# Rescheduling one block kernel: output-projection PSUM banks, depthwise-conv tap interleaving, rotary-angle placement, and the residual and chunk-tail order

A Trainium2 kernel in raw Bass, reviewed for correctness before it was run.

## The reference

~~~python
import math
import jax, jax.numpy as jnp
from jax import lax
import numpy as np
D_MODEL = 1024
BATCH = 1
SEQ = 2048
DEPTH = 1
CHUNK = 64
PLE_DIM = 256
CONV_DIM = 512
CONV_WIDTH = 31
N_HEADS = 8
N_KV_HEADS = 2
HEAD_DIM = 64
ATTN_DIM = N_HEADS * HEAD_DIM
KV_DIM = N_KV_HEADS * HEAD_DIM
GROUP = N_HEADS // N_KV_HEADS
WINDOW = 128
WINDOW_CHUNKS = WINDOW // CHUNK
ROPE_THETA = 10000.0
D_FF = 2816
FFN_CONV_WIDTH = 3
N_BRANCHES = 2
EPS = 1e-6
IN_DIM = 2 * CONV_DIM + ATTN_DIM + 2 * KV_DIM + N_BRANCHES * D_MODEL
kernel_name = "hybrid_conformer_swa_sink_gated_block"
def rms_norm(x, g):
    xf = x.astype(jnp.float32)
    y = xf * lax.rsqrt(jnp.mean(xf * xf, axis=-1, keepdims=True) + EPS)
    return (y * g.astype(jnp.float32)).astype(x.dtype)
def layer_norm(x, g, b):
    xf = x.astype(jnp.float32)
    mu = jnp.mean(xf, axis=-1, keepdims=True)
    var = jnp.mean(jnp.square(xf - mu), axis=-1, keepdims=True)
    y = (xf - mu) * lax.rsqrt(var + EPS)
    return (y * g.astype(jnp.float32) + b.astype(jnp.float32)).astype(x.dtype)
def causal_depthwise_conv(x, w, b):
    K, C = w.shape
    y = lax.conv_general_dilated(
        x, w[:, None, :].astype(x.dtype), window_strides=(1,), padding=[(K - 1, 0)],
        dimension_numbers=('NWC', 'WIO', 'NWC'), feature_group_count=C)
    return y + b.astype(x.dtype)
def apply_rope(t, positions):
    half = HEAD_DIM // 2
    inv_freq = ROPE_THETA ** (-jnp.arange(half, dtype=jnp.float32) / half)
    ang = positions.astype(jnp.float32)[..., None] * inv_freq
    cos = jnp.cos(ang)[:, :, None, :]
    sin = jnp.sin(ang)[:, :, None, :]
    tf = t.astype(jnp.float32)
    t1, t2 = tf[..., :half], tf[..., half:]
    return jnp.concatenate([t1 * cos - t2 * sin, t2 * cos + t1 * sin], axis=-1).astype(t.dtype)
def sliding_window_sink_attention(q, k, v, sinks):
    B, S = q.shape[0], q.shape[1]
    nc = S // CHUNK
    qc = q.reshape(B, nc, CHUNK, N_KV_HEADS, GROUP, HEAD_DIM)
    kc = k.reshape(B, nc, CHUNK, N_KV_HEADS, HEAD_DIM)
    vc = v.reshape(B, nc, CHUNK, N_KV_HEADS, HEAD_DIM)
    def band(t):
        pad = jnp.zeros_like(t[:, :WINDOW_CHUNKS - 1])
        tp = jnp.concatenate([pad, t], axis=1)
        return jnp.concatenate([tp[:, j:j + nc] for j in range(WINDOW_CHUNKS)], axis=2)
    kb, vb = band(kc), band(vc)
    scale = HEAD_DIM ** -0.5
    scores = jnp.einsum('bnqhgd,bnkhd->bnhgqk', qc, kb,
                        preferred_element_type=jnp.float32) * scale
    key_chunk = (jnp.arange(nc)[:, None] - (WINDOW_CHUNKS - 1)
                 + jnp.arange(WINDOW)[None, :] // CHUNK)
    valid = (key_chunk >= 0)[None, :, None, None, None, :]
    scores = jnp.where(valid, scores, -jnp.inf)
    sink = sinks.astype(jnp.float32).reshape(1, 1, N_KV_HEADS, GROUP, 1, 1)
    m = jnp.maximum(jnp.max(scores, axis=-1, keepdims=True), sink)
    pr = jnp.exp(scores - m)
    denom = jnp.sum(pr, axis=-1, keepdims=True) + jnp.exp(sink - m)
    pr = (pr / denom).astype(v.dtype)
    out = jnp.einsum('bnhgqk,bnkhd->bnqhgd', pr, vb)
    return out.reshape(B, S, ATTN_DIM)
def _normal(k, shape, scale):
    return jax.random.normal(k, shape, jnp.float32) * scale
def setup_inputs(seed: int = 0) -> dict:
    key = jax.random.key(seed)
    ks = jax.random.split(key, 24)
    L, D = DEPTH, D_MODEL
    gain = lambda k, n: 1.0 + _normal(k, (L, n), 0.05)
    return {
        "x": _normal(ks[0], (BATCH, SEQ, D), 1.0),
        "p": _normal(ks[1], (DEPTH, BATCH, SEQ, PLE_DIM), 1.0),
        "positions": (jnp.arange(SEQ, dtype=jnp.int32)[None, :]
                      + jax.random.randint(ks[2], (BATCH, 1), 0, 1024, dtype=jnp.int32)),
        "g_pre_mix": gain(ks[3], D),
        "w_in": _normal(ks[4], (L, D, IN_DIM), D ** -0.5),
        "conv_dw_w": _normal(ks[5], (L, CONV_WIDTH, CONV_DIM), CONV_WIDTH ** -0.5),
        "conv_dw_b": _normal(ks[6], (L, CONV_DIM), 0.02),
        "conv_ln_g": gain(ks[7], CONV_DIM),
        "conv_ln_b": _normal(ks[8], (L, CONV_DIM), 0.02),
        "w_conv_out": _normal(ks[9], (L, CONV_DIM, D), CONV_DIM ** -0.5),
        "attn_sinks": _normal(ks[10], (L, N_HEADS), 1.0),
        "w_attn_out": _normal(ks[11], (L, ATTN_DIM, D), ATTN_DIM ** -0.5),
        "w_out": _normal(ks[12], (L, D, D), D ** -0.5),
        "g_post_mix": gain(ks[13], D),
        "g_pre_ffn": gain(ks[14], D),
        "w_up": _normal(ks[15], (L, D, 2 * D_FF), D ** -0.5),
        "ffn_dw_w": _normal(ks[16], (L, FFN_CONV_WIDTH, D_FF), FFN_CONV_WIDTH ** -0.5),
        "ffn_dw_b": _normal(ks[17], (L, D_FF), 0.02),
        "w_down": _normal(ks[18], (L, D_FF, D), D_FF ** -0.5),
        "g_post_ffn": gain(ks[19], D),
        "w_ple": _normal(ks[20], (L, PLE_DIM, D), PLE_DIM ** -0.5),
        "w_ple_gate": _normal(ks[21], (L, D, D), D ** -0.5),
    }
def reference(x, p, positions, g_pre_mix, w_in, conv_dw_w, conv_dw_b, conv_ln_g, conv_ln_b,
              w_conv_out, attn_sinks, w_attn_out, w_out, g_post_mix, g_pre_ffn, w_up,
              ffn_dw_w, ffn_dw_b, w_down, g_post_ffn, w_ple, w_ple_gate):
    B, S, D = x.shape
    h = x
    split_at = [2 * CONV_DIM, 2 * CONV_DIM + ATTN_DIM, 2 * CONV_DIM + ATTN_DIM + KV_DIM,
                2 * CONV_DIM + ATTN_DIM + 2 * KV_DIM]
    for i in range(DEPTH):
        u = rms_norm(h, g_pre_mix[i])
        z = u @ w_in[i]
        z_glu, q, k, v, z_gate = jnp.split(z, split_at, axis=-1)
        a, b = jnp.split(z_glu, 2, axis=-1)
        c = a * jax.nn.sigmoid(b)
        c = causal_depthwise_conv(c, conv_dw_w[i], conv_dw_b[i])
        c = jax.nn.silu(layer_norm(c, conv_ln_g[i], conv_ln_b[i]))
        y_conv = c @ w_conv_out[i]
        q = apply_rope(q.reshape(B, S, N_HEADS, HEAD_DIM), positions)
        k = apply_rope(k.reshape(B, S, N_KV_HEADS, HEAD_DIM), positions)
        v = v.reshape(B, S, N_KV_HEADS, HEAD_DIM)
        y_attn = sliding_window_sink_attention(q, k, v, attn_sinks[i]) @ w_attn_out[i]
        gates = jax.nn.sigmoid(z_gate).reshape(B, S, N_BRANCHES, D)
        y = gates[:, :, 0, :] * y_conv + gates[:, :, 1, :] * y_attn
        h = h + rms_norm(y @ w_out[i], g_post_mix[i])
        u = rms_norm(h, g_pre_ffn[i])
        gate, val = jnp.split(u @ w_up[i], 2, axis=-1)
        gate = causal_depthwise_conv(gate, ffn_dw_w[i], ffn_dw_b[i])
        f = (jax.nn.gelu(gate, approximate=True) * val) @ w_down[i]
        h = h + rms_norm(f, g_post_ffn[i])
        h = h + (p[i] @ w_ple[i]) * jax.nn.sigmoid(h @ w_ple_gate[i])
    return h
_drawn_inputs = setup_inputs
def setup_inputs(seed=0):
    import zlib
    import numpy as np
    out = dict(_drawn_inputs(seed))
    spreads = {}
    factors = {'conv_ln_b': 3.695, 'attn_sinks': 8.0, 'ffn_dw_b': 5.066}
    for name, (base, spread) in spreads.items():
        noise = np.random.default_rng([zlib.crc32(name.encode()), seed]).standard_normal(out[name].shape)
        drawn = base * np.exp(spread * noise) if base else spread * noise
        out[name] = __import__('jax').numpy.asarray(drawn.astype(out[name].dtype))
    for name, factor in factors.items():
        out[name] = (out[name] * factor).astype(out[name].dtype)
    return out
~~~

## The kernel before

This version passed the check below.

Parts that the change does not touch are left out, as marked.

~~~python
from contextlib import ExitStack
import numpy as np
import concourse.bass as bass
from concourse import mybir
F32 = mybir.dt.float32
F32R = mybir.dt.float32r
I32 = mybir.dt.int32
ALU = mybir.AluOpType
ACT = mybir.ActivationFunctionType
AX = mybir.AxisListType
ds = bass.ds
P = 128
D = 1024
SEQ = 2048
T = 512
CHUNKS = SEQ // T
TT = T // P
KD_ = D // P
CONV = 512
NC = CONV // P
TAPS = 31
HALO = TAPS - 1
EARLY = 15
LATE = TAPS - EARLY
TAPS_A, TAPS_B = 6, 10
HEADS = 8
HD = 64
PAIRS = HEADS // 2
CH = 64
SUB = T // CH
FF = 2816
NF = FF // P
F1 = 16
F2 = NF - F1
PLE = 256
NP = PLE // P
EPS = 1e-6
SCALE = HD ** -0.5
SLOTS = 2
B_GLU = 0
B_QKV = B_GLU + 2 * NC
B_GA = B_QKV + PAIRS + 2
B_MRG = B_GA + KD_
B_WO = B_MRG + 2 * KD_
# ... lines 45 to 48 left out
B_WP = B_DN2 + F2 * KD_ // 8
B_PG = B_WP + NP * KD_ // 8
NB = B_PG + KD_
assert NB == 122 and all(b % 2 == 0 for b in (B_QKV, B_GA, B_MRG, B_WO, B_UP1, B_DN1, B_UP2, B_DN2, B_WP, B_PG, NB))
COLS = {}
# ... lines 54 to 59 left out
NCOL = sum(w for _, w in COLS.values())
N_X, N_LN, N_POST, N_PRE, N_PF = range(5)
NORMS = 5
Q_LN, Q_POST, Q_PRE, Q_PF = 0, NC, NC + KD_, NC + 2 * KD_
NQ = NC + 3 * KD_
TWO_PI = 2 * np.pi
# ... lines 66 to 68 left out
MAGIC = 1.5 * 2 ** 23
PI_IN = 3.1415925
def build_kernel(nc, x, p, positions, weights, columns, identity, out):
    with ExitStack() as ctx:
# ... lines 73 to 81 left out
        K = 1024
# ... lines 83 to 156 left out
        s_sinke = sb("s_sinke", [P, 2, PAIRS], F32)
        s_den = sb("s_den", [P, 2, PAIRS], F32)
        s_rec = sb("s_rec", [P, 2, PAIRS], F32)
        ps = ctx.enter_context(nc.psum_tensor("ps", [P, 8, T], F32))
        SMALL, BC = 6, 7
        XT_BANK = 2
        QK_BANK = 2, 3, 0, 1, 4
        V_BANK = 5
        GA_BANK = 2
        SC = 0
        PV = 6
        GB_BANK, CV_BANK, AT_BANK = (0, 2), (1, 3), (4, 5)
        WO_BANK = 0, 1, 2, 3, 4, 5, 0, 1
        DN1_BANK = 4
        DN2_BANK = 4, 5, 0, 1
        PLE_BANK = 2, 3, 4, 5, 0, 1, 2, 3
        PG_BANK = 4, 5, 0, 1, 2, 3, 4, 5
        OT_BANK = 6, 7, 0, 1
        def column(name, i=0):
            first, n = COLS[name]
            return col[:, ds(first + i, 1)] if not isinstance(i, int) else col[:, first + i:first + i + 1]
        def column_range(name):
            first, n = COLS[name]
            return col[:, first:first + n]
        def four(ap):
            return ap.rearrange("p (t n) -> p t n", t=TT)
        def sem(name):
            return ctx.enter_context(nc.semaphore(name))
# ... lines 185 to 216 left out
        SETUPS = 7
        block = ctx.enter_context(nc.Block())
        @block.sync
        def _(sp):
            sp.dma_start(col[:, :], columns).then_inc(const_loaded, 16)
            sp.dma_start(ident[:, :], identity).then_inc(const_loaded, 16)
            def load_x(token):
                sp.dma_start(x_rows[:, :, :], x[ds(token, T), :].rearrange("(t p) d -> p t d", p=P)).then_inc(x_loaded, 16)
                sp.dma_start(pos_i[:, :], positions[0:1, ds(token, T)].broadcast_to([P, T])).then_inc(pos_loaded, 16)
            load_x(0)
            with sp.Fori(0, CHUNKS) as c:
                def load_blocks(first, count):
                    with sp.Fori(0, count // 2) as i:
                        for par in range(2):
                            sp.wait_ge(w_lo_ready, c * NB + 2 * i + (first + par + 1))
                            sp.dma_start(w_stage[:, par].rearrange("p k n -> p (k n)"),
                                         weights[2 * i + (first + par)]).then_inc(w_loaded[par], 16)
                load_blocks(0, B_UP1)
                sp.wait_ge(c_lo, c * NC + NC)
                sp.dma_start(p_rows[:, :, :], p[ds(c * T, T), :].rearrange("(t p) d -> p t d", p=P)).then_inc(p_loaded, 16)
                load_blocks(B_UP1, NB - B_UP1)
                load_x(((c + 1) & (CHUNKS - 1)) * T)
# ... lines 239 to 247 left out
        def _(act):
# ... lines 249 to 256 left out
            act.wait_ge(setup, SETUPS)
            def x_square(c, t):
                if t == 0:
                    act.wait_ge(x_loaded, c * 16 + 16)
                copy(junk[:, :], x_rows[:, t], ACT.Square, accum_out=x_ss[:, t:t + 1]).then_inc(x_squared, 1)
                act.wait_ge(x_squared, c * TT + t + 1)
            def root(src, count):
                copy(n_root[:, :], src, ACT.Sqrt, bias=column("eps"), scale=1.0 / count).then_inc(root_ready, 1)
            for t in range(TT):
                x_square(0, t)
            root(x_ss[:, :], D)
            with act.Fori(0, CHUNKS) as c:
# ... lines 269 to 274 left out
                def done(b):
                    act.wait_ge(block_done, c * NB + b + (1 + SLOTS))
                def square(q, src, slot):
                    act.wait_ge(ss_added, c * NQ + q + 1)
                    copy(sq[:, slot], src, ACT.Square).then_inc(sq_ready, 1)
                split(0, 0)
                split(0, 1)
# ... lines 282 to 295 left out
                act.wait_ge(trig_ready, c * 2 + 1)
                copy(sin_t[:, :], trig[:, 0], ACT.Sin, scale=column("sin_sign")).then_inc(trig_done, 1)
                act.wait_ge(trig_ready, c * 2 + 2)
                copy(cos_t[:, :], trig[:, 1], ACT.Sin).then_inc(trig_done, 1)
# ... lines 300 to 302 left out
                for j in range(NC):
                    if j >= 2:
                        split(B_GLU // 2 + j + 1, 0)
                    done(B_GLU + max(2 * j + 1, 3))
                    act.wait_ge(glu_done, c * NC + j + 1)
                    copy(glu_sg[:, j % 2], ps[:, 2 * j + 1], ACT.Sigmoid).then_inc(glu_sig, 1)
                    if j >= 2:
                        split(B_GLU // 2 + j + 1, 1)
# ... lines 311 to 372 left out
                def gate_b_tile(i, n):
                    act.wait_ge(merged, c * KD_ + 2 * i + (n + 1))
                    copy(gate_b[:, n], ps[:, GB_BANK[n]], ACT.Sigmoid).then_inc(gate_b_ready, 1)
                def centred_square(j):
                    act.wait_ge(ln_centred, c * NC + j + 1)
# ... lines 378 to 389 left out
                for j in range(NC):
                    act.wait_ge(ln_scaled, c * NC + j + 1)
                    if j >= 2:
                        act.wait_ge(c_lo, c * NC + j - 1)
                    copy(silu_c[:, j % 2], conv_acc[:, j], ACT.Silu, bias=column("ln_b", j)).then_inc(silu_ready, 1)
                    act.wait_ge(silu_ready, c * NC + j + 1)
                    copy(ca_hi[:, j], silu_c[:, j % 2], ACT.Copy).then_inc(c_hi, 1)
# ... lines 397 to 417 left out
                def out_projection(j):
                    done(B_WO + max(j, 3))
                    square(Q_POST + j, ps[:, WO_BANK[j]], j % 2)
                    copy(acc[:, j], ps[:, WO_BANK[j]], ACT.Copy).then_inc(y2_out, 1)
                for b in range(2, 6):
                    split_block(B_WO + b)
                act.wait_ge(merged, c * KD_ + (KD_ + 2))
                out_projection(0)
                out_projection(1)
# ... lines 427 to 438 left out
                def mid_tiles(i):
                    for n in range(2):
                        act.wait_ge(ss_added, c * NQ + Q_PRE + 2 * i + (n + 1))
                        act.wait_ge(h_mid, c * KD_ + 2 * i + (n + 1))
                        copy(y_hi[:, 2 * i + n], h[:, 2 * i + n], ACT.Identity, bias=0.0,
                             scale=column("g_pre_ffn", 2 * i + n)).then_inc(u2_hi, 1)
                        copy(sq[:, n], h[:, 2 * i + n], ACT.Square).then_inc(sq_ready, 1)
                with act.Fori(0, 2) as i:
# ... lines 447 to 457 left out
                def up(i, n, first_block, first_tile, splits=True):
# ... lines 459 to 462 left out
                    copy(g_conv[:, n], g_in[:, n, 0:T], ACT.Identity, bias=column("ffn_b", 2 * i + (first_tile + n)),
                         scale=column("ffn_w", 6 * i + 3 * (first_tile + n))).then_inc(tap0_ready, 1)
                    if splits:
                        split(first_block // 2 + 2 * i + (n + 1), 1)
# ... lines 467 to 484 left out
                for k in range(NP):
                    act.wait_ge(pt_done, c * NP + k + 1)
                    copy(f_hi[:, F1 - NP + k], ps[:, PV + k], ACT.Copy).then_inc(p_hi, 1)
                with act.Fori(0, F2 // 2) as i:
                    for n in range(2):
                        up(i, n, B_UP2, F1)
# ... lines 491 to 496 left out
                    square(Q_PF + j, acc[:, j], j % 2)
                act.wait_ge(ssum_done, c * (NORMS - 1) + 4)
                root(ps[:, SMALL, 0:TT], D)
                for j in range(6):
                    if j == 0:
                        split(B_WP // 2 + 1, 0)
                    done(B_WP + j // 4)
                    copy(ple[:, j], ps[:, PLE_BANK[j]], ACT.Copy).then_inc(ple_out, 1)
                def h3_tiles(i):
                    for n in range(2):
                        act.wait_ge(h3_mid, c * KD_ + 2 * i + (n + 1))
                        copy(y_hi[:, 2 * i + n], h[:, 2 * i + n], ACT.Copy).then_inc(h3_hi, 1)
                split(B_PG // 2, 1)
                with act.Fori(0, 2) as i:
                    h3_tiles(i)
                split(B_PG // 2 + 1, 0)
                h3_tiles(2)
                split(B_PG // 2 + 1, 1)
                h3_tiles(3)
                for j in range(6, KD_):
                    copy(ple[:, j], ps[:, PLE_BANK[j]], ACT.Copy).then_inc(ple_out, 1)
                def ple_gate(j):
                    done(B_PG + max(j, 3))
                    act.wait_ge(out_ready, c * KD_ + j + 1)
                    copy(ple_sg[:, j % 2], ps[:, PG_BANK[j]], ACT.Sigmoid).then_inc(ple_sig, 1)
                def out_rows(f):
                    act.wait_ge(ot_done, c * KD_ + f + 1)
                    copy(ple[:, f], ps[:, OT_BANK[f % 4]], ACT.Copy).then_inc(os_out, 1)
                    act.wait_ge(os_out, c * KD_ + f + 5)
                    act.dma_start(out[ds(c * T, T), P * f:P * f + P].rearrange("(t p) d -> p t d", p=P),
                                  four(ple[:, f])).then_inc(out_stored, 16)
                split(B_PG // 2 + 2, 0)
                split(B_PG // 2 + 2, 1)
                ple_gate(0)
                ple_gate(1)
                split(B_PG // 2 + 3, 0)
                ple_gate(2)
                ple_gate(3)
                split(B_PG // 2 + 3, 1)
                ple_gate(4)
                out_rows(0)
                ple_gate(5)
                out_rows(1)
                ple_gate(6)
                out_rows(2)
                out_rows(3)
                ple_gate(7)
                for t in range(TT):
                    x_square(c + 1, t)
                    out_rows(4 + t)
                root(x_ss[:, :], D)
            act.wait_ge(out_stored, (CHUNKS + 1) * 16 * KD_)
        @block.tensor
        def _(pe):
            pe.sem_inc(block_done, SLOTS)
            pe.wait_ge(const_loaded, 32)
            pe.wait_ge(setup, SETUPS)
            with pe.Fori(0, CHUNKS) as c:
                def ready(b):
                    pe.wait_ge(w_lo_ready, c * NB + b + (1 + SLOTS))
                def product(bank, par, kk, hi, lo, start, stop):
                    nc.tensor.matmul(bank, w_hi[:, par, kk], hi, start=start, stop=False)
                    nc.tensor.matmul(bank, w_hi[:, par, kk], lo, start=False, stop=False)
                    return nc.tensor.matmul(bank, w_lo[:, par, kk], hi, start=False, stop=stop)
                def full_block(b, par, bank, hi, lo, between=None):
                    ready(b)
                    for k in range(8):
                        if k == 4 and between is not None:
                            between()
                        last = product(ps[:, bank], par, k, hi[:, k], lo[:, k], k == 0, k == 7)
                    last.then_inc(block_done, 1)
                def four_by_tile(b, banks, hi, lo, hi_there, lo_there):
                    for k in range(8):
                        if k % 2 == 0:
                            ready(b + k // 2)
                        pe.wait_ge(hi_there, c * KD_ + (k + 1))
                        par, first = k // 2 % 2, k % 2 * 4
                        for o in range(4):
                            nc.tensor.matmul(ps[:, banks[o]], w_hi[:, par, first + o], hi[:, k], start=(k == 0), stop=False)
# ... lines 576 to 606 left out
                for j in range(PAIRS + 1):
                    glu_tile = QK_BANK[j] // 2
                    pe.wait_ge(glu_done, c * NC + (glu_tile + 3))
                    full_block(B_QKV + j, j % 2, QK_BANK[j], u_hi, u_lo)
                ready(B_QKV + PAIRS + 1)
# ... lines 612 to 661 left out
                def attention_outs(i, b, par):
                    ready(b)
                    for n in range(2):
                        pe.wait_ge(merged, c * KD_ + 2 * i + (n + 1))
                        for k in range(NC):
                            last = product(ps[:, AT_BANK[n]], par, NC * n + k, ca_hi[:, NC + k], ca_lo[:, NC + k],
                                           k == 0, k == NC - 1)
                    last.then_inc(block_done, 1)
                def conv_outs(i, b, par):
                    ready(b)
                    pe.wait_ge(merged, c * KD_ + 2 * i + 2)
                    for k in range(NC):
                        pe.wait_ge(c_lo, c * NC + (k + 1))
# ... lines 675 to 685 left out
                token_sums(N_LN, Q_LN + NC)
                pe.wait_ge(gate_b_ready, c * KD_ + 1)
                full_block(B_MRG + 3, 1, GB_BANK[0], u_hi, u_lo, between=lambda: spread(N_LN))
                conv_outs(0, B_MRG + 4, 0)
                pe.wait_ge(gate_b_ready, c * KD_ + 2)
                full_block(B_MRG + 5, 1, GB_BANK[1], u_hi, u_lo)
                attention_outs(1, B_MRG + 6, 0)
                conv_outs(1, B_MRG + 7, 1)
                with pe.Fori(2, KD_ // 2) as i:
                    for n in range(2):
                        pe.wait_ge(gate_b_ready, c * KD_ + 2 * i + (n - 1))
                        full_block(B_MRG + 4 * i + n, n, GB_BANK[n], u_hi, u_lo)
                    attention_outs(i, B_MRG + 4 * i + 2, 0)
                    conv_outs(i, B_MRG + 4 * i + 3, 1)
                pe.wait_ge(merged, c * KD_ + (KD_ + 0))
                pe.wait_ge(part_a_ready, c * KD_ + KD_)
                four_by_tile(B_WO, WO_BANK[0:4], y_hi, y_lo, y_hi_ready, y_lo_ready)
                pe.wait_ge(merged, c * KD_ + (KD_ + 2))
                for j in range(4, KD_):
                    if j >= 6:
                        pe.wait_ge(y2_out, c * KD_ + (j - 6 + 1 + 4))
                    full_block(B_WO + j, j % 2, WO_BANK[j], y_hi, y_lo)
                token_sums(N_POST, Q_POST + KD_)
                spread(N_POST)
                pe.wait_ge(y2_out, c * KD_ + (KD_ + 4))
                four_by_tile(B_UP1, (0, 1, 2, 3), y_hi, y_lo, u2_hi, u2_lo)
                token_sums(N_PRE, Q_PRE + KD_)
                full_block(B_UP1 + 4, 0, 4, y_hi, y_lo, between=lambda: spread(N_PRE))
                full_block(B_UP1 + 5, 1, 5, y_hi, y_lo)
                def up_pair(i, n, first_block, first_tile):
                    pe.wait_ge(val_read, c * NF + 2 * i + (first_tile + n + 1))
                    for half in range(2):
                        full_block(first_block + 4 * i + 2 * n + half, half, 2 * n + half, y_hi, y_lo)
                up_pair(1, 1, B_UP1, 0)
                with pe.Fori(2, F1 // 2) as i:
                    for n in range(2):
                        up_pair(i, n, B_UP1, 0)
                with pe.Fori(0, KD_ // 2) as i:
                    for n in range(2):
                        pe.wait_ge(d1_out, c * KD_ + 2 * i + (n + 1))
# ... lines 726 to 800 left out
        def _(dve):
            V = nc.vector
# ... lines 803 to 807 left out
            V.memset(v_even[:, :, :], 0.0).then_inc(setup, 1)
            V.memset(conv_halo[:, :, :], 0.0).then_inc(setup, 1)
            V.memset(ffn_halo[:, :, :], 0.0).then_inc(setup, 1)
            V.memset(s_den[:, :, :], 0.0).then_inc(setup, 1)
            dve.wait_ge(const_loaded, 32)
            dve.wait_ge(setup, SETUPS)
            def norm(c, n, src, count):
                at = (c * NORMS + n) * 6
                dve.wait_ge(root_ready, c * NORMS + (n + 1))
                V.tensor_scalar(n_var[:, :], src, 1.0 / count, EPS, ALU.mult, ALU.add).then_inc(norm_step, 1)
                V.reciprocal(n_r[:, :], n_root[:, :]).then_inc(norm_step, 1)
                dve.wait_ge(norm_step, at + 2)
# ... lines 820 to 827 left out
                V.tensor_tensor(diag[:, :, :], ident[:, :].unsqueeze(1).broadcast_to([P, TT, P]),
                                n_r[:, :].unsqueeze(2).broadcast_to([P, TT, P]), ALU.mult).then_inc(diag_ready, 1)
            def angles(c):
                dve.wait_ge(pos_loaded, c * 16 + 16)
                step = [0]
# ... lines 833 to 836 left out
                trig_link(V.tensor_copy(angle[:, :], pos_i[:, :]))
                trig_link(V.tensor_scalar(angle[:, :], angle[:, :], column("inv_freq"), None, ALU.mult))
                for s in range(2):
                    r = trig[:, s]
                    trig_link(V.tensor_scalar(turns[:, :], angle[:, :], float(1 / TWO_PI), 0.25 * s, ALU.mult, ALU.add))
                    trig_link(V.tensor_scalar(turns[:, :], turns[:, :], MAGIC, -MAGIC, ALU.add, ALU.add))
                    trig_link(V.scalar_tensor_tensor(r, turns[:, :], -C1, angle[:, :], ALU.mult, ALU.add))
                    trig_link(V.scalar_tensor_tensor(r, turns[:, :], -C2, r, ALU.mult, ALU.add))
                    trig_link(V.scalar_tensor_tensor(r, turns[:, :], -C3, r, ALU.mult, ALU.add))
                    trig_link(V.tensor_scalar(r, r, s * np.pi / 2, PI_IN, ALU.add, ALU.min))
                    V.tensor_scalar(r, r, -PI_IN, None, ALU.max).then_inc(trig_ready, 1)
                assert step[0] == 14
            angles(0)
            norm(0, N_X, x_ss[:, :], D)
            with dve.Fori(0, CHUNKS) as c:
                def done(b):
                    dve.wait_ge(block_done, c * NB + b + (1 + SLOTS))
                def zero_sum(which):
                    V.memset(ssum[:, :], 0.0).then_inc(ss_zeroed, 1)
                def add_square(q, slot, which):
                    dve.wait_ge(ss_zeroed, c * 4 + (which + 1))
                    dve.wait_ge(sq_ready, c * NQ + q + 1)
                    dve.wait_ge(ss_added, c * NQ + q + 2)
                    V.tensor_tensor(ssum[:, :], ssum[:, :], sq[:, slot], ALU.add).then_inc(ss_added, 1)
                dve.wait_ge(bc_ready, c * NORMS + N_X + 1)
                for j in range(KD_ + 1):
                    if j < KD_:
                        dve.wait_ge(h_loaded, c * KD_ + j + 1)
                        if j >= 2:
                            dve.wait_ge(u_ready, c * KD_ + j - 1)
                        V.scalar_tensor_tensor(u_tmp[:, j % 2], h[:, j], column("g_pre_mix", j), ps[:, BC],
                                               ALU.mult, ALU.mult).then_inc(ut_ready, 1)
                    if j >= 1:
                        dve.wait_ge(u_hi_ready, c * KD_ + j)
                        V.tensor_tensor(u_lo[:, j - 1], u_tmp[:, (j - 1) % 2], u_hi[:, j - 1].bitcast(F32),
                                        ALU.subtract).then_inc(u_ready, 1)
                def tap(j, t, count):
                    src = conv_in[:, ds(j, 1), t:t + T].rearrange("p o t -> p (o t)")
                    dst = conv_acc[:, ds(j, 1)].rearrange("p o t -> p (o t)")
                    if t == 0:
                        V.tensor_scalar(dst, src, column("conv_w", j * TAPS), column("conv_b", j),
                                        ALU.mult, ALU.add).then_inc(conv_tap, 1)
                    else:
                        dve.wait_ge(conv_tap, c * (NC * TAPS) + count)
                        V.scalar_tensor_tensor(dst, src, column("conv_w", j * TAPS + t), dst, ALU.mult,
                                               ALU.add).then_inc(conv_tap, 1)
                dve.wait_ge(glu_sig, c * NC + 1)
                V.tensor_copy(conv_in[:, :, 0:HALO], conv_halo[:, :, :]).then_inc(halo_in, 1)
                with dve.Fori(0, NC // 2) as i:
                    dve.wait_ge(halo_in, c + 1)
                    for n in range(2):
                        dve.wait_ge(glu_sig, c * NC + 2 * i + (n + 1))
                        V.tensor_tensor(conv_in[:, 2 * i + n, HALO:], ps[:, 4 * i + 2 * n], glu_sg[:, n], ALU.mult).then_inc(glu_done, 1)
                        dve.wait_ge(glu_done, c * NC + 2 * i + (n + 3))
                        for t in range(EARLY):
                            tap(2 * i + n, t, (2 * i + n) * EARLY + t)
                    dve.wait_ge(conv_tap, c * (NC * TAPS) + (2 * i + 2) * EARLY)
                dve.wait_ge(trig_done, c * 2 + 2)
                V.tensor_copy(k_dup[:, :, 0:CH], k_dup[:, :, T:T + CH]).then_inc(k_halo, 1)
                dve.wait_ge(k_halo, c + 1)
                for j in range(PAIRS + 1):
                    if j == PAIRS:
                        V.memset(q_diag[:, :, :, :], 0.0).then_inc(q_zeroed, 1)
                    at = (c * (PAIRS + 1) + j) * 2
                    done(B_QKV + j)
                    dve.wait_ge(rope_swapped, c * (PAIRS + 1) + j + 1)
                    V.tensor_tensor(rope_a[:, j % 2], ps[:, QK_BANK[j]], cos_t[:, :], ALU.mult).then_inc(rope_step, 1)
                    V.tensor_tensor(rope_b[:, j % 2], rope_b[:, j % 2], sin_t[:, :], ALU.mult).then_inc(rope_step, 1)
                    dve.wait_ge(rope_step, at + 2)
                    if j < PAIRS:
                        V.tensor_tensor(qT[:, j], rope_a[:, j % 2], rope_b[:, j % 2], ALU.add).then_inc(rope_done, 1)
                    else:
                        for g in range(2):
                            for to in range(2):
# ... lines 911 to 926 left out
                            V.memset(prev_bias[:, :], 0.0)
                        link(V.tensor_reduce(s_max[:, s], scores, AX.X, ALU.max))
                        link(V.scalar_tensor_tensor(s_m[:, s], s_max[:, s], SCALE, column_range("sinks"), ALU.mult, ALU.max))
                        V.tensor_tensor(s_sink[:, s], column_range("sinks"), s_m[:, s], ALU.subtract)
                        V.tensor_scalar(s_neg[:, s], s_m[:, s], -1.0, None, ALU.mult).then_inc(sm_ready, 1)
                def attend(i, more):
                    step = [0]
                    def link(ins):
                        step[0] += 1
                        ins.then_inc(pn_step, 1)
                        dve.wait_ge(pn_step, c * (SUB // 2 * 4) + i * 4 + step[0])
                    def taps(first, end):
                        for t in range(first, end):
                            tap(i, EARLY + t, NC * EARLY + i * LATE + t)
                    for s in range(2):
                        dve.wait_ge(exp_done, c * SUB + 2 * i + (s + 1))
                        link(V.tensor_tensor(s_den[:, s], s_den[:, s], s_sinke[:, s], ALU.add))
                        link(V.reciprocal(s_rec[:, s], s_den[:, s]))
                        V.tensor_tensor(prob[:, s], prob[:, s], s_rec[:, s].unsqueeze(2).broadcast_to([P, PAIRS, P]),
                                        ALU.mult).then_inc(pn_ready, 1)
                    V.tensor_copy(conv_halo[:, ds(i, 1)], conv_in[:, ds(i, 1), T:])
                    taps(0, TAPS_A if more else LATE)
                    if more:
                        score_maxima(i + 1)
                        taps(TAPS_A, TAPS_B)
                    for s in range(2):
                        dve.wait_ge(ao_hi, c * SUB + 2 * i + (s + 1))
                        now = ds(2 * CH * i + CH * s, CH)
                        ao = four(ps[:, PV + s])
                        V.tensor_tensor(ca_lo[0:CH, NC:, now], ao[0:CH, :, 0:CH], ca_hi[0:CH, NC:, now].bitcast(F32), ALU.subtract)
                        V.tensor_tensor(ca_lo[CH:P, NC:, now], ao[CH:P, :, CH:P], ca_hi[CH:P, NC:, now].bitcast(F32),
                                        ALU.subtract).then_inc(ao_lo, 1)
                    if more:
                        taps(TAPS_B, LATE)
                        dve.wait_ge(conv_tap, c * (NC * TAPS) + NC * EARLY + i * LATE + LATE)
                score_maxima(0)
                with dve.Fori(0, SUB // 2 - 1) as i:
                    attend(i, True)
                attend(SUB // 2 - 1, False)
                dve.wait_ge(conv_tap, c * (NC * TAPS) + NC * TAPS)
                for j in range(1, NC):
                    V.tensor_tensor(ssum[:, :], conv_acc[:, 0] if j == 1 else ssum[:, :], conv_acc[:, j], ALU.add).then_inc(ln_summed, 1)
                    dve.wait_ge(ln_summed, c * (NC - 1) + j)
                dve.wait_ge(mean_ready, c + 1)
                for j in range(NC):
                    V.scalar_tensor_tensor(conv_acc[:, j], ps[:, BC], -1.0 / CONV, conv_acc[:, j], ALU.mult,
                                           ALU.add).then_inc(ln_centred, 1)
                zero_sum(0)
# ... lines 975 to 986 left out
                with dve.Fori(0, KD_ // 2) as i:
                    done(B_MRG + 4)
                    done(B_MRG + 4 * i + 3)
                    for n in range(2):
                        item = c * KD_ + 2 * i + (n + 1)
                        V.tensor_tensor(part_a[:, n], ps[:, CV_BANK[n]], gate_a[:, 2 * i + n], ALU.mult).then_inc(part_a_ready, 1)
                        dve.wait_ge(gate_b_ready, item)
                        V.tensor_tensor(part_b[:, n], ps[:, AT_BANK[n]], gate_b[:, n], ALU.mult).then_inc(merged, 1)
                        dve.wait_ge(part_a_ready, item)
                        dve.wait_ge(merged, item + 2)
                        V.tensor_tensor(y_tmp[:, n], part_a[:, n], part_b[:, n], ALU.add).then_inc(yt_ready, 1)
                        dve.wait_ge(y_hi_ready, item)
# ... lines 999 to 1001 left out
                zero_sum(1)
                with dve.Fori(0, KD_ // 2) as i:
                    for n in range(2):
                        add_square(Q_POST + 2 * i + n, n, 1)
                    dve.wait_ge(ss_added, c * NQ + 2 * i + (Q_POST + 4))
                norm(c, N_POST, ps[:, SMALL, 0:TT], D)
                zero_sum(2)
                dve.wait_ge(bc_ready, c * NORMS + N_POST + 1)
                def normed(j, gain, step):
                    V.scalar_tensor_tensor(h_tmp[:, j % 2], acc[:, j], column(gain, j), ps[:, BC],
                                           ALU.mult, ALU.mult).then_inc(step, 1)
                def residual(j, step, there):
                    dve.wait_ge(step, c * KD_ + j + 1)
                    V.tensor_tensor(h[:, j], h[:, j], h_tmp[:, j % 2], ALU.add).then_inc(there, 1)
                normed(0, "g_post_mix", mid_step)
                for j in range(KD_ + 2):
                    if j + 1 < KD_:
                        if j >= 1:
                            dve.wait_ge(h_mid, c * KD_ + j)
                        normed(j + 1, "g_post_mix", mid_step)
                    if j < KD_:
                        residual(j, mid_step, h_mid)
                    if 1 <= j <= KD_:
                        dve.wait_ge(u2_hi, c * KD_ + j)
                        V.scalar_tensor_tensor(y_lo[:, j - 1], h[:, j - 1], column("g_pre_ffn", j - 1),
                                               y_hi[:, j - 1].bitcast(F32), ALU.mult, ALU.subtract).then_inc(u2_lo, 1)
                    if j >= 2:
                        add_square(Q_PRE + j - 2, j % 2, 2)
                norm(c, N_PRE, ps[:, SMALL, 0:TT], D)
                def up(i, first_block, first_tile, banks=(0, 2)):
                    together = first_tile == 0 and isinstance(i, int) and i == 0
                    if not together:
                        dve.wait_ge(f_lo_ready, c * NF + 2 * i + first_tile)
# ... lines 1035 to 1065 left out
                up(1, B_UP1, 0, banks=(4, 2))
                with dve.Fori(2, F1 // 2) as i:
                    up(i, B_UP1, 0)
                for k in range(NP):
                    dve.wait_ge(p_hi, c * NP + k + 1)
                    V.tensor_tensor(f_lo[:, F1 - NP + k], ps[:, PV + k], f_hi[:, F1 - NP + k].bitcast(F32),
                                    ALU.subtract).then_inc(p_lo, 1)
                with dve.Fori(0, F2 // 2) as i:
                    up(i, B_UP2, F1)
                zero_sum(3)
                for j in range(KD_):
                    done(B_DN2 + (F2 * (j + 1) - 1) // 8)
                    V.tensor_tensor(acc[:, j], acc[:, j], ps[:, DN2_BANK[j % 4]], ALU.add).then_inc(d2_acc, 1)
                    if j >= 1:
                        add_square(Q_PF + j - 1, (j - 1) % 2, 3)
                add_square(Q_PF + KD_ - 1, (KD_ - 1) % 2, 3)
                norm(c, N_PF, ps[:, SMALL, 0:TT], D)
                dve.wait_ge(bc_ready, c * NORMS + N_PF + 1)
                normed(0, "g_post_ffn", h3_step)
                for j in range(KD_ + 1):
                    if j + 1 < KD_:
                        if j >= 1:
                            dve.wait_ge(h3_mid, c * KD_ + j)
                        normed(j + 1, "g_post_ffn", h3_step)
                    if j < KD_:
                        residual(j, h3_step, h3_mid)
                    if j >= 1:
                        dve.wait_ge(h3_hi, c * KD_ + j)
                        V.tensor_tensor(y_lo[:, j - 1], h[:, j - 1], y_hi[:, j - 1].bitcast(F32),
                                        ALU.subtract).then_inc(h3_lo, 1)
                with dve.Fori(0, KD_ // 2) as i:
                    dve.wait_ge(ple_out, c * KD_ + KD_)
                    for n in range(2):
                        item = c * KD_ + 2 * i + (n + 1)
                        dve.wait_ge(ple_sig, item + 2)
                        V.tensor_tensor(ple_t[:, n], ple[:, 2 * i + n], ple_sg[:, n], ALU.mult).then_inc(ple_mul, 1)
                        dve.wait_ge(ple_mul, item)
                        V.tensor_tensor(h[:, 2 * i + n], h[:, 2 * i + n], ple_t[:, n], ALU.add).then_inc(out_ready, 1)
                    dve.wait_ge(out_ready, c * KD_ + 2 * i + 4)
                angles(c + 1)
                norm(c + 1, N_X, x_ss[:, :], D)
def _tiles(w, rows, cols):
    return [w[r * P:(r + 1) * P, n * P:(n + 1) * P] for r, n in zip(rows, cols)]
def weight_stream(w_in, w_conv_out, w_attn_out, w_out, w_up, w_down, w_ple, w_ple_gate):
    tiles = []
    def column_of(w, n, rows=None):
        tiles.extend(_tiles(w, rows or range(w.shape[0] // P), [n] * (len(rows) if rows else w.shape[0] // P)))
    def four_by_tile(w, columns):
        for k in range(8):
            for n in columns:
                tiles.extend(_tiles(w, [k], [n]))
    def pairs(w, js, second):
# ... lines 1118 to 1121 left out
    pairs(w_in, range(2, NC), NC)
    first = 2 * NC
    for j in range(PAIRS + 2):
        column_of(w_in, first + j)
    first += PAIRS + 2
    for j in range(KD_):
        column_of(w_in, first + j)
    for j in range(0, KD_, 2):
        column_of(w_in, first + KD_ + j)
        column_of(w_in, first + KD_ + j + 1)
        column_of(w_attn_out, j)
# ... lines 1133 to 1155 left out
def column_array(g_pre_mix, conv_dw_w, conv_dw_b, conv_ln_g, conv_ln_b, g_post_mix, g_pre_ffn, ffn_dw_w, ffn_dw_b,
# ... lines 1157 to 1164 left out
    parts = {
# ... lines 1166 to 1169 left out
        "inv_freq": np.tile(inv_freq, P // half)[:, None], "sin_sign": sign[:, None],
# ... lines 1171 to 1173 left out
def kernel(x, p, positions, g_pre_mix, w_in, conv_dw_w, conv_dw_b, conv_ln_g, conv_ln_b, w_conv_out, attn_sinks,
# ... lines 1175 to 1190 left out
    args = {k: nc.dram_tensor(f"in_{k}", a.shape, mybir.dt.from_np(a.dtype), kind="ExternalInput").ap()
            for k, a in arrays.items()}
    out = nc.dram_tensor("out_h", (SEQ, D), F32, kind="ExternalOutput").ap()
# ... lines 1194 to 1197 left out
~~~

## The change

The change shortens dependency stalls without altering the arithmetic. The output projection gets PSUM banks that are already free while the last merge tiles are still being read, so the tensor engine can start earlier and drop two mid-stream waits. The depthwise convolution interleaves two or four channel tiles, so consecutive vector instructions no longer depend on each other, and half of the early taps fill gaps in the rotary loop. Rotary angles move into the vector engine's idle time after the normalised input is built, and the next chunk's row statistics and root are issued before the last output rows.

~~~diff
--- before.py
+++ after.py
@@ -165,9 +165,9 @@
         GA_BANK = 2
         SC = 0
         PV = 6
         GB_BANK, CV_BANK, AT_BANK = (0, 2), (1, 3), (4, 5)
-        WO_BANK = 0, 1, 2, 3, 4, 5, 0, 1
+        WO_BANK = 0, 2, 6, 7, 1, 3, 4, 5
         DN1_BANK = 4
         DN2_BANK = 4, 5, 0, 1
         PLE_BANK = 2, 3, 4, 5, 0, 1, 2, 3
         PG_BANK = 4, 5, 0, 1, 2, 3, 4, 5
@@ -505,11 +505,11 @@
                 def h3_tiles(i):
                     for n in range(2):
                         act.wait_ge(h3_mid, c * KD_ + 2 * i + (n + 1))
                         copy(y_hi[:, 2 * i + n], h[:, 2 * i + n], ACT.Copy).then_inc(h3_hi, 1)
+                h3_tiles(0)
                 split(B_PG // 2, 1)
-                with act.Fori(0, 2) as i:
-                    h3_tiles(i)
+                h3_tiles(1)
                 split(B_PG // 2 + 1, 0)
                 h3_tiles(2)
                 split(B_PG // 2 + 1, 1)
                 h3_tiles(3)
@@ -539,13 +539,18 @@
                 out_rows(1)
                 ple_gate(6)
                 out_rows(2)
                 out_rows(3)
+                x_square(c + 1, 0)
+                x_square(c + 1, 1)
                 ple_gate(7)
-                for t in range(TT):
-                    x_square(c + 1, t)
-                    out_rows(4 + t)
+                out_rows(4)
+                out_rows(5)
+                x_square(c + 1, 2)
+                x_square(c + 1, 3)
                 root(x_ss[:, :], D)
+                out_rows(6)
+                out_rows(7)
             act.wait_ge(out_stored, (CHUNKS + 1) * 16 * KD_)
         @block.tensor
         def _(pe):
             pe.sem_inc(block_done, SLOTS)
@@ -696,16 +701,14 @@
                         pe.wait_ge(gate_b_ready, c * KD_ + 2 * i + (n - 1))
                         full_block(B_MRG + 4 * i + n, n, GB_BANK[n], u_hi, u_lo)
                     attention_outs(i, B_MRG + 4 * i + 2, 0)
                     conv_outs(i, B_MRG + 4 * i + 3, 1)
-                pe.wait_ge(merged, c * KD_ + (KD_ + 0))
-                pe.wait_ge(part_a_ready, c * KD_ + KD_)
+                pe.wait_ge(gate_b_ready, c * KD_ + KD_)
                 four_by_tile(B_WO, WO_BANK[0:4], y_hi, y_lo, y_hi_ready, y_lo_ready)
                 pe.wait_ge(merged, c * KD_ + (KD_ + 2))
                 for j in range(4, KD_):
-                    if j >= 6:
-                        pe.wait_ge(y2_out, c * KD_ + (j - 6 + 1 + 4))
                     full_block(B_WO + j, j % 2, WO_BANK[j], y_hi, y_lo)
+                pe.wait_ge(y2_out, c * KD_ + (4 + 4))
                 token_sums(N_POST, Q_POST + KD_)
                 spread(N_POST)
                 pe.wait_ge(y2_out, c * KD_ + (KD_ + 4))
                 four_by_tile(B_UP1, (0, 1, 2, 3), y_hi, y_lo, u2_hi, u2_lo)
@@ -845,9 +848,8 @@
                     trig_link(V.scalar_tensor_tensor(r, turns[:, :], -C3, r, ALU.mult, ALU.add))
                     trig_link(V.tensor_scalar(r, r, s * np.pi / 2, PI_IN, ALU.add, ALU.min))
                     V.tensor_scalar(r, r, -PI_IN, None, ALU.max).then_inc(trig_ready, 1)
                 assert step[0] == 14
-            angles(0)
             norm(0, N_X, x_ss[:, :], D)
             with dve.Fori(0, CHUNKS) as c:
                 def done(b):
                     dve.wait_ge(block_done, c * NB + b + (1 + SLOTS))
@@ -869,33 +871,40 @@
                     if j >= 1:
                         dve.wait_ge(u_hi_ready, c * KD_ + j)
                         V.tensor_tensor(u_lo[:, j - 1], u_tmp[:, (j - 1) % 2], u_hi[:, j - 1].bitcast(F32),
                                         ALU.subtract).then_inc(u_ready, 1)
-                def tap(j, t, count):
-                    src = conv_in[:, ds(j, 1), t:t + T].rearrange("p o t -> p (o t)")
-                    dst = conv_acc[:, ds(j, 1)].rearrange("p o t -> p (o t)")
-                    if t == 0:
+                angles(c)
+                def tap(j, t, count, beside):
+                    src = conv_in[:, j, ds(t, T)]
+                    dst = conv_acc[:, j]
+                    if isinstance(t, int) and t == 0:
                         V.tensor_scalar(dst, src, column("conv_w", j * TAPS), column("conv_b", j),
                                         ALU.mult, ALU.add).then_inc(conv_tap, 1)
                     else:
-                        dve.wait_ge(conv_tap, c * (NC * TAPS) + count)
-                        V.scalar_tensor_tensor(dst, src, column("conv_w", j * TAPS + t), dst, ALU.mult,
+                        dve.wait_ge(conv_tap, c * (NC * TAPS) + (count - beside + 1))
+                        V.scalar_tensor_tensor(dst, src, column("conv_w", t + j * TAPS), dst, ALU.mult,
                                                ALU.add).then_inc(conv_tap, 1)
+                def early_taps(pair, first, end):
+                    for t in range(first, end):
+                        for n in range(2):
+                            tap(2 * pair + n, t, 2 * (pair * EARLY + t) + n, 2)
+                def glu(pair):
+                    for j in (2 * pair, 2 * pair + 1):
+                        dve.wait_ge(glu_sig, c * NC + j + 1)
+                        V.tensor_tensor(conv_in[:, j, HALO:], ps[:, 2 * j], glu_sg[:, j % 2], ALU.mult).then_inc(glu_done, 1)
+                    dve.wait_ge(glu_done, c * NC + 2 * pair + 4)
                 dve.wait_ge(glu_sig, c * NC + 1)
                 V.tensor_copy(conv_in[:, :, 0:HALO], conv_halo[:, :, :]).then_inc(halo_in, 1)
-                with dve.Fori(0, NC // 2) as i:
-                    dve.wait_ge(halo_in, c + 1)
-                    for n in range(2):
-                        dve.wait_ge(glu_sig, c * NC + 2 * i + (n + 1))
-                        V.tensor_tensor(conv_in[:, 2 * i + n, HALO:], ps[:, 4 * i + 2 * n], glu_sg[:, n], ALU.mult).then_inc(glu_done, 1)
-                        dve.wait_ge(glu_done, c * NC + 2 * i + (n + 3))
-                        for t in range(EARLY):
-                            tap(2 * i + n, t, (2 * i + n) * EARLY + t)
-                    dve.wait_ge(conv_tap, c * (NC * TAPS) + (2 * i + 2) * EARLY)
+                dve.wait_ge(halo_in, c + 1)
+                glu(0)
+                early_taps(0, 0, EARLY)
+                glu(1)
+                V.tensor_copy(conv_halo[:, :, :], conv_in[:, :, T:])
                 dve.wait_ge(trig_done, c * 2 + 2)
                 V.tensor_copy(k_dup[:, :, 0:CH], k_dup[:, :, T:T + CH]).then_inc(k_halo, 1)
                 dve.wait_ge(k_halo, c + 1)
                 for j in range(PAIRS + 1):
+                    early_taps(1, EARLY * j // (PAIRS + 1), EARLY * (j + 1) // (PAIRS + 1))
                     if j == PAIRS:
                         V.memset(q_diag[:, :, :, :], 0.0).then_inc(q_zeroed, 1)
                     at = (c * (PAIRS + 1) + j) * 2
                     done(B_QKV + j)
@@ -935,17 +944,16 @@
                         step[0] += 1
                         ins.then_inc(pn_step, 1)
                         dve.wait_ge(pn_step, c * (SUB // 2 * 4) + i * 4 + step[0])
                     def taps(first, end):
-                        for t in range(first, end):
-                            tap(i, EARLY + t, NC * EARLY + i * LATE + t)
+                        for n in range(first, end):
+                            tap(n % NC, i * (LATE // NC) + (EARLY + n // NC), i * LATE + (NC * EARLY + n), NC)
                     for s in range(2):
                         dve.wait_ge(exp_done, c * SUB + 2 * i + (s + 1))
                         link(V.tensor_tensor(s_den[:, s], s_den[:, s], s_sinke[:, s], ALU.add))
                         link(V.reciprocal(s_rec[:, s], s_den[:, s]))
                         V.tensor_tensor(prob[:, s], prob[:, s], s_rec[:, s].unsqueeze(2).broadcast_to([P, PAIRS, P]),
                                         ALU.mult).then_inc(pn_ready, 1)
-                    V.tensor_copy(conv_halo[:, ds(i, 1)], conv_in[:, ds(i, 1), T:])
                     taps(0, TAPS_A if more else LATE)
                     if more:
                         score_maxima(i + 1)
                         taps(TAPS_A, TAPS_B)
@@ -1014,11 +1022,14 @@
                     dve.wait_ge(step, c * KD_ + j + 1)
                     V.tensor_tensor(h[:, j], h[:, j], h_tmp[:, j % 2], ALU.add).then_inc(there, 1)
                 normed(0, "g_post_mix", mid_step)
                 for j in range(KD_ + 2):
+                    if j == 0:
+                        residual(0, mid_step, h_mid)
+                        normed(1, "g_post_mix", mid_step)
+                        continue
                     if j + 1 < KD_:
-                        if j >= 1:
-                            dve.wait_ge(h_mid, c * KD_ + j)
+                        dve.wait_ge(h_mid, c * KD_ + j)
                         normed(j + 1, "g_post_mix", mid_step)
                     if j < KD_:
                         residual(j, mid_step, h_mid)
                     if 1 <= j <= KD_:
@@ -1082,11 +1093,14 @@
                 norm(c, N_PF, ps[:, SMALL, 0:TT], D)
                 dve.wait_ge(bc_ready, c * NORMS + N_PF + 1)
                 normed(0, "g_post_ffn", h3_step)
                 for j in range(KD_ + 1):
+                    if j == 0:
+                        residual(0, h3_step, h3_mid)
+                        normed(1, "g_post_ffn", h3_step)
+                        continue
                     if j + 1 < KD_:
-                        if j >= 1:
-                            dve.wait_ge(h3_mid, c * KD_ + j)
+                        dve.wait_ge(h3_mid, c * KD_ + j)
                         normed(j + 1, "g_post_ffn", h3_step)
                     if j < KD_:
                         residual(j, h3_step, h3_mid)
                     if j >= 1:
@@ -1101,9 +1115,8 @@
                         V.tensor_tensor(ple_t[:, n], ple[:, 2 * i + n], ple_sg[:, n], ALU.mult).then_inc(ple_mul, 1)
                         dve.wait_ge(ple_mul, item)
                         V.tensor_tensor(h[:, 2 * i + n], h[:, 2 * i + n], ple_t[:, n], ALU.add).then_inc(out_ready, 1)
                     dve.wait_ge(out_ready, c * KD_ + 2 * i + 4)
-                angles(c + 1)
                 norm(c + 1, N_X, x_ss[:, :], D)
 def _tiles(w, rows, cols):
     return [w[r * P:(r + 1) * P, n * P:(n + 1) * P] for r, n in zip(rows, cols)]
 def weight_stream(w_in, w_conv_out, w_attn_out, w_out, w_up, w_down, w_ple, w_ple_gate):
~~~

## The check

The check is the build for the chip, then a run in the instruction-level simulator with its race detector on. The run must end, and the outputs must be finite and agree with the reference within bounds. The ways it can end:

A. it passes
B. a data race: two accesses to the same memory (SBUF, PSUM or DRAM) that nothing orders, a PSUM bank conflict among them
C. a semaphore race: a wait that different increments can meet, or an increment or clear that is not ordered with a wait and can change what the wait sees
D. deadlock or hang: instructions wait on each other for ever, whether the build finds the cycle, the simulator stops, or the run times out
E. NaN or inf turns up in an output or on the way
F. wrong values: finite, but they differ from the reference by more than the check allows
G. a read of memory that was never written or still holds another tile's data, or an access out of bounds
H. the build refuses the kernel: no space, an operand or instruction that the hardware rules do not allow, or a check of the builder such as low-precision accumulation
I. the chip stops the program with an error

## The review, before the run

**Output-projection banks.** `WO_BANK = 0, 2, 6, 7, 1, 3, 4, 5`.
- Banks 0 and 2 are `GB_BANK`. ACT's sigmoid is their last reader, and `pe.wait_ge(gate_b_ready, c * KD_ + KD_)` covers all eight reads.
- Banks 6 and 7 are `SMALL` and `BC`, last read for the layer norm. `conv_outs` has already waited for `c_lo` = 4. That follows `silu_ready`, then `ln_scaled`, so those reads are over.
- Banks 1 and 3 are read by `part_a`, and the explicit `part_a_ready` wait is gone. `four_by_tile` still waits for `y_hi_ready` up to 8. `y_hi` 8 follows `yt_ready` 8, which DVE issues after `dve.wait_ge(part_a_ready, item)`. Ordered.
- Banks 4 and 5 are covered by `merged` = KD_+2.
- `token_sums(N_POST)` and `spread` write 6 and 7 again. `y2_out` carries an offset of 4 (the old `j - 6 + 1 + 4` and `KD_ + 4` agree). So `4 + 4` means copies 0..3 are done, which includes banks 6 and 7. Each square precedes its copy on ACT.

**Convolution taps.**
- Early count is `2 * (pair * EARLY + t) + n`, giving 0..29 and 30..59. Late count is `i * LATE + 60 + n`, giving 60..123. The total of 124 matches the final wait of `NC * TAPS`.
- A wait of `count - beside + 1` proves that item `count - beside` is finished. With 2 beside, that is tap t-1 of the same tile.
- At the early/late seam, n=2 (tile 2) has count 62 and waits for 59. Its predecessor is item 58. n=3 waits for 60 and needs item 59. Tiles 0 and 1 need items 28 and 29. All are covered.
- Late t is `4i + 15 + n // 4`, covering 15..30 per tile in the old order. The largest slice end is 30+512 = 542, the row length. Values do not change.
- `glu(pair)` waits for `2 * pair + 4`, which with the offset of 2 means both products are done. `conv_halo` is rewritten after `halo_in` and after all four products. The `k_halo` wait follows it on the same queue.

**Angles.**
- ACT's reads of `trig` are over, because DVE waited for the previous chunk's `trig_done`.
- The next `pos_i` load follows later weight splits, which follow ACT's sines.
- The sharp question is ACT's order. If the sines' wait on `trig_ready` came before the `u_hi` copies, DVE (which now needs all `u_hi_ready` first) would hang. The copies are not shown. Blocks 2 to 5 need splits after some of those copies and before the GLU loop, and the three lines hidden after the sines cannot hold both. So the copies most likely come first.
- `angle` and `turns` must not share bytes with `u_tmp`, `u_hi` or `u_lo`; the memory map is hidden.

**Residual loops.** At j=0, `residual(0)` then `normed(1)` uses different `h_tmp` halves. `normed(2)` still waits for `h_mid` or `h3_mid` = 1. The `continue` skips nothing that ran at j=0 before. `h3_tiles(0)` needs `h3_mid` 2, which DVE reaches before it waits for `h3_hi` 1. No cycle.

**Chunk tail.**
- `out_rows(4)` and `out_rows(5)` read banks 6 and 7 before `root`, so the next `spread(N_X)` into bank 7 stays ordered through `root_ready` and `diag_ready`.
- `out_rows(6)` and `out_rows(7)` read banks 0 and 1 after `root`. The next shown writer of those banks should be the GLU product, which needs `u_hi_ready` from ACT, later in ACT's program.
- The early `x_square` calls need only `x_loaded`, which SP issues after weight loads whose splits ACT has already run. `x_squared` counts are unchanged.
- `junk` is now written before `done(B_PG + 7)`. That is a race if `junk` shares bytes with `y_hi` or `y_lo`.

**Build.** Dynamic `ds(t, T)` and a dynamic column offset use forms already present. Static `ds` was already used too.

**Least trusted place:** hidden buffer sharing for `junk`, `angle` and `turns`, then ACT's hidden order around the sines.

Chances: A 72%, B 13%, C 2%, D 6%, E 1%, F 2%, G 1%, H 2%, I 1%.

Forecast: A

## The result

The version failed with a semaphore race.

~~~text
SemaphoreRace: The program ends on core 0 but no engine of the core is ordered after these semaphore increments. Wait for each on core 0 before the program ends (a plain Pool drain also waits for Pool's own DMAs):
  semaphore $102 pos_loaded: SP (I-223) (incremented it to 80)
~~~

## The repair

A later version passed the same check. Against the failing version:

~~~diff
--- before.py
+++ after.py
@@ -1111,18 +1111,19 @@
                     dve.wait_ge(ple_out, c * KD_ + KD_)
                     for n in range(2):
                         item = c * KD_ + 2 * i + (n + 1)
                         dve.wait_ge(ple_sig, item + 2)
                         V.tensor_tensor(ple_t[:, n], ple[:, 2 * i + n], ple_sg[:, n], ALU.mult).then_inc(ple_mul, 1)
                         dve.wait_ge(ple_mul, item)
                         V.tensor_tensor(h[:, 2 * i + n], h[:, 2 * i + n], ple_t[:, n], ALU.add).then_inc(out_ready, 1)
                     dve.wait_ge(out_ready, c * KD_ + 2 * i + 4)
                 norm(c + 1, N_X, x_ss[:, :], D)
+            dve.wait_ge(pos_loaded, (CHUNKS + 1) * 16)
 def _tiles(w, rows, cols):
     return [w[r * P:(r + 1) * P, n * P:(n + 1) * P] for r, n in zip(rows, cols)]
 def weight_stream(w_in, w_conv_out, w_attn_out, w_out, w_up, w_down, w_ple, w_ple_gate):
     tiles = []
     def column_of(w, n, rows=None):
         tiles.extend(_tiles(w, rows or range(w.shape[0] // P), [n] * (len(rows) if rows else w.shape[0] // P)))
     def four_by_tile(w, columns):
         for k in range(8):
             for n in columns:
~~~

## Why

**The fault.** The rotary angles move from one chunk ahead to the current chunk, but the loads that feed them still run one chunk ahead. The last position load is left with no waiter.

**The increments.** SP calls `load_x(0)` once before its loop. Inside `with sp.Fori(0, CHUNKS) as c:` it calls `load_x(((c + 1) & (CHUNKS - 1)) * T)` once per trip. `CHUNKS` is 2048 / 512 = 4, so there are five calls. Each one issues the `pos_i` load with `.then_inc(pos_loaded, 16)`, so the semaphore passes through 16, 32, 48, 64 and 80. The fifth call belongs to trip c = 3, where the mask wraps the token back to 0. It prefetches for a fifth chunk that does not exist.

**The waits.** The wait shown on this semaphore is in `angles(c)`: `dve.wait_ge(pos_loaded, c * 16 + 16)`.
- Before the change, `angles(0)` waited for 16. `angles(c + 1)` at the end of the four trips waited for 32, 48, 64 and 80. That matches five loads and five waits.
- After the change, `angles(0)` and `angles(c + 1)` are gone and `angles(c)` runs at c = 0..3. It waits for 16, 32, 48 and 64. Nothing waits for 80.

The old fifth `angles` call computed a result that no chunk used, but its wait also drained the last DMA. Removing the surplus work removed that drain too.

The message follows directly. The program ends with an SP increment of `pos_loaded` to 80 that no engine is ordered after. The report says this in its own terms, so no left-out line waits for it either.

**Why only this semaphore.** The twin load in the same function increments `x_loaded`, also five times, to 80. ACT still calls `x_square(c + 1, 0)`, whose wait at c = 3 is 4 * 16 + 16 = 80. That wait says nothing about the position load, which is a separate DMA with its own semaphore.

**The repair.** One line is added after DVE's chunk loop: `dve.wait_ge(pos_loaded, (CHUNKS + 1) * 16)`. Its value is 5 * 16 = 80, the full count of all five loads. DVE cannot finish until the last load has completed, so the end of the program is ordered after it. This is a real ordering and so a cure, although the data fetched by that load is still unused.

Not issuing the load on the last trip should also remove the fault. That is not run, and the paired `x` load would have to keep meeting ACT's wait for 80.

**What has nothing to do with it.** The repair leaves alone the output-projection banks, the tap interleaving, the residual order and the order of `x_square`, `root` and `out_rows`. The repaired version passes with all of them in place.

**Not settled.** The run does not show how long the fifth load was actually in flight when the program ended.

## On a chip

The outputs of this run would very likely be right, because in the code shown nothing reads `pos_i` after `angles(3)`. If the load were still in flight at the end, it could write SBUF or raise its semaphore after the program had finished. The Trainium skill's "DMA: Bandwidth & Descriptors" page requires a semaphore to be 0 at its first DMA use, so harm to a following program is an inference from that rule, not run.

## The review in hindsight

The review forecast A and gave C 2%. The omission is under Angles: "The next `pos_i` load follows later weight splits, which follow ACT's sines." Nothing in the run contradicts that step, but it checks only that the buffer is not overwritten too early. Whether every load still has a waiter was not asked.

The review did count `conv_tap`, `y2_out` and `x_squared`, and it looked at who waits for `x_loaded`. It never counted `pos_loaded`, the DMA semaphore whose wait in `angles` went from being called with c + 1 to being called with c.

The printed lines were enough to raise the doubt, unless a left-out line waited for 80. `load_x(0)` plus four calls in the loop make 80. `c * 16 + 16` with c at most 3 makes 64. The neighbouring wait in `x_square(c + 1, 0)` still reaches 80, and that contrast points to the gap.

Its clearances of the banks, the tap counts and the tail order are consistent with the repaired version passing.

## What to carry to other kernels

When a consumer moves from "next chunk" to "this chunk", recount the semaphore of the DMA that feeds it over the whole program: compare the total of the increments with the largest value that some engine waits for. A prefetch that wraps on the last trip leaves one extra DMA, and a consumer call that looks redundant may be the only thing that drains it. Checking that a buffer is not overwritten early does not answer this; check also that every DMA is waited for before the program ends. Count each semaphore separately, because a wait on an earlier sibling load from the same helper does not cover it.
